# A change to a kernel

A Trainium2 kernel in raw Bass. Each change is traced through the code before it is run; then its result is given, and at the end why.

## The inputs

From the reference program:

~~~python
D_MODEL = 1024
BATCH = 1
SEQ = 256
DEPTH = 2
GRID_W = 64
CTX_LEN = 256
N_EVEN = (DEPTH + 1) // 2
N_ODD = DEPTH // 2
EPS = 1e-6
ROPE_BASE = 10000.0
BLOCK = 128
F_GROUPS = 4
F_GROUP_DIM = 128
F_WIDTH = F_GROUPS * F_GROUP_DIM
MLA_HEADS = 8
MLA_NOPE = 64
MLA_ROPE = 32
MLA_V = 64
MLA_Q_RANK = 384
MLA_KV_RANK = 256
MLA_WIDTH = MLA_HEADS * MLA_V
MLA_SCALE = 1.0 / math.sqrt(MLA_NOPE + MLA_ROPE)
EVEN_SPLITS = (F_WIDTH, F_WIDTH, MLA_Q_RANK, MLA_KV_RANK, MLA_ROPE, MLA_WIDTH)
EVEN_IN = sum(EVEN_SPLITS)
KV_COL0 = 2 * F_WIDTH + MLA_Q_RANK
KV_COL1 = KV_COL0 + MLA_KV_RANK + MLA_ROPE
EVEN_OUT = F_WIDTH + MLA_WIDTH
GQA_HEADS = 16
GQA_KV_HEADS = 4
GQA_GROUP = GQA_HEADS // GQA_KV_HEADS
GQA_HEAD_DIM = 64
WINDOW = 128
GQA_Q = GQA_HEADS * GQA_HEAD_DIM
GQA_KV = GQA_KV_HEADS * GQA_HEAD_DIM
GQA_WIDTH = GQA_Q
GQA_SCALE = 1.0 / math.sqrt(GQA_HEAD_DIM)
ODD_SPLITS = (GQA_Q, GQA_KV, GQA_KV, GQA_WIDTH)
ODD_IN = sum(ODD_SPLITS)
HEAD_DIM = 64
N_BRANCH = 4
def setup_inputs(seed=0):
    out = dict(first_inputs(seed))
    for name, value in second_inputs(seed + 1).items():
        if name != "x":
            out[name + "_2"] = value
    return out
def setup_inputs(seed=0):
    import zlib
    import numpy as np
    out = dict(_drawn_inputs(seed))
    spreads = {}
    factors = {'ctx': 3.235,
     'b_mod': 4.642,
     'norm_g': 8.0,
     'e_q_norm': 8.0,
     'e_w_qb': 4.067,
     'e_kv_norm': 8.0,
     'o_sink': 8.0,
     'b_ada_2': 3.238,
     'pool_scale_2': 24.47,
     'b_up_2': 8.0}
    for name, (base, spread) in spreads.items():
        noise = np.random.default_rng([zlib.crc32(name.encode()), seed]).standard_normal(out[name].shape)
        drawn = base * np.exp(spread * noise) if base else spread * noise
        out[name] = __import__('jax').numpy.asarray(drawn.astype(out[name].dtype))
    for name, factor in factors.items():
        out[name] = (out[name] * factor).astype(out[name].dtype)
    return out
~~~

## The kernel

This version passes the check below. Parts that the changes do not touch are left out, as marked.

~~~python
from contextlib import ExitStack
import concourse.bass as bass
from concourse import mybir
F32 = mybir.dt.float32
F32R = mybir.dt.float32r
I32 = mybir.dt.int32
ALU = mybir.AluOpType
ACT = mybir.ActivationFunctionType
AX_X = mybir.AxisListType.X
P = 128
D = 1024
KD = D // P
N = 256
TC = N // P
TALL = 2 * TC
COLS = 512
# ... lines 17 to 56 left out
LAYER_SLABS = (halves("in2", "in0", "in1", "in3", "in4", "forget")
               + [s for j in range(8) for s in halves(f"gate{j}")]
# ... lines 59 to 66 left out
FIRST_MODS = [("shift0", 2, False), ("scale0", 2, False), ("shift1", 2, False),
              ("scale1", 2, False), ("gate0", 2, True), ("gate1", 1, True),
              ("next shift", 1, False), ("next scale", 1, False)]
PE_MODS = 2
START_ORDER = [(c, 2 * h + q) for h in range(2) for c in range(PE_MODS) for q in range(2)]
LAYER_MODS = [("g1", 1, True), ("sh2", 1, False), ("sc2", 1, False), ("g2", 1, True),
              ("next shift", 1, False), ("next scale", 1, False)]
def mod_jobs(mods, c, group):
    _, streams, rows = mods[c]
    if not rows:
        return [(("mod", c), group)]
    return [(("mod", c, v, h), group) for v in range(streams) for h in range(2)]
# ... lines 79 to 130 left out
def layer_jobs(last=False):
# ... lines 132 to 137 left out
    for g in range(8):
# ... lines 139 to 142 left out
        if g == 0:
            jobs += [((s, 0, i), lo) for s in ("gate",) for i in range(2)] + [(("mixT",), (6,))]
            jobs += [((s, 0, i), lo) for s in ("prod",) for i in range(2)]
# ... lines 146 to 150 left out
            jobs += mod_jobs(LAYER_MODS, 0, lo)
    jobs += [(("o", h, t), lo) for h in range(2) for t in range(TC)]
    jobs += mod_jobs(LAYER_MODS, 1, (6,)) + mod_jobs(LAYER_MODS, 2, (7,)) + mod_jobs(LAYER_MODS, 3, lo)
    jobs += [(("x2T", t, b), (4 + 2 * t + b,)) for t in range(TC) for b in range(2)]
    jobs += [(("upt", t), (4 + t,)) for t in range(TC)]
    for j in range(9):
        if j < 8:
            jobs += [(("up", j, i), lo) for i in range(2 if j == 0 else 4)]
        if j == 1:
            jobs += [(("down", t, h), (4 + 2 * t + h,)) for t in range(TC) for h in range(2)]
        if j == 8 and not last:
# ... lines 162 to 169 stand in the diff
        n = turn.get(group, 0)
        turn[group] = n + 1
        bank = group[n % len(group)]
        assert name not in place, name
        place[name] = (bank, held[bank])
        held[bank] += 1
    return place, held
FIRST_PLACE, FIRST_HELD = place_jobs(first_jobs())
LAYER_PLACE, LAYER_HELD = place_jobs(layer_jobs())
LAST_PLACE, _ = place_jobs(layer_jobs(last=True))
COUNTS = {
    "dve_order": (0, 0), "act_order": (0, 0), "pool_order": (0, 0),
    "xn_ready": (2 * TALL, 2 * TC), "acc_used": (len(FIRST_MODS), len(LAYER_MODS)),
    "tanh_done": (12, 0), "q_lat": (4 + 4, 0), "kpe_ready": (1 + 2, 0), "okv_act": (2, 0),
    "even_high": (len(EVEN_SPLIT), 0), "even_low": (len(EVEN_SPLIT), 0), "even_free": (len(EVEN_SPLIT), 0),
    "h_ready": (KD, 0), "h_whole": (KD, 0),
    "max_ready": (3 * MH + GH, 8), "exp_done": (GH, 0), "p_ready": (MH + GH, 8),
    "cols_ready": (0, 1), "angles_ready": (1, 0), "rotary_ready": (1, 0),
    "exponent_ready": (1, 0), "ctanh_done": (1, 0), "rotated": (0, 2), "forget_act": (0, 1), "forget_ready": (0, 1),
    "forget_zero": (2, 0), "masks_ready": (1, 0), "silu_ready": (1, 0), "split_free": (len(FIRST_SPLIT), len(SPLIT_SLABS)),
    "piece_high": (0, len(IN_PIECES)), "piece_low": (0, len(IN_PIECES)),
# ... lines 191 to 196 stand in the diff
        self.layer = layer
        self.last = layer == LAYERS - 1
        self.place = FIRST_PLACE if layer is None else LAST_PLACE if self.last else LAYER_PLACE
        self.mods = FIRST_MODS if layer is None else LAYER_MODS
        self.slabs = FIRST_SLABS if layer is None else LAYER_SLABS
        self.splits = FIRST_SPLIT if layer is None else SPLIT_SLABS
    def of(self, before, per, n):
        return n if self.layer is None else self.layer * per + (before + n)
    def at(self, name, n):
        return self.of(*COUNTS[name], n)
    def bank(self, job, n):
        b, i = self.place[job]
        return b, self.of(FIRST_HELD[b], LAYER_HELD[b], i + n)
# ... lines 210 to 226 left out
        self.eng, self.sem, self.n, self.start, self.sec = eng, sem, 0, 0, None
    def section(self, sec, per=0):
        self.sec, self.per = sec, per
# ... lines 230 to 234 left out
def program(nc, t, out):
    ctx = ExitStack()
    with ctx:
        def sb(name, shape, dt=F32, where=ctx):
            return where.enter_context(nc.sbuf_tensor(name, shape, dt))
        def sem(name):
            return ctx.enter_context(nc.semaphore(name))
        bank = [ctx.enter_context(nc.psum_tensor(f"bank{b}", [P, COLS], F32)) for b in range(8)]
# ... lines 243 to 297 left out
        def sums(sec, c, v=0):
# ... lines 299 to 369 left out
        hcol = sb("halved_gate_bias", [P, 32], where=hyb)
# ... lines 371 to 388 left out
        tanhg = sb("gate_tanh", [P, 2, COLS], where=hyb)
# ... lines 390 to 413 left out
        selh = tanhg[0:FH, :, :].rearrange("p a n -> p (a n)").rearrange("p (h n) -> p h n", h=FH)
# ... lines 415 to 424 left out
        full = [sem(f"bank_full{b}") for b in range(8)]
# ... lines 426 to 430 left out
        S = {name: sem(name) for name in COUNTS}
        def w_slab(name, h, l):
# ... lines 433 to 454 left out
            if name[:4] == "gate":
# ... lines 456 to 478 left out
        def mod_source(sec, c):
            name = sec.mods[c][0]
            if sec.layer is None and c < 6:
                n, at = int(name[-1]), D * ("shift", "scale", "gate").index(name[:-1])
                return t["w_mod"][n], t["b_mod"][n], at
            at = {"next shift": 0, "next scale": 1, "g1": 2, "sh2": 3, "sc2": 4, "g2": 5}[name]
# ... lines 485 to 491 left out
        def _(sp):
# ... lines 493 to 513 left out
            def load_first_biases():
                w = t["b_in_2"][0:1]
                b, n = Section().bank(("mod", 7), 1)
# ... lines 517 to 523 left out
            for l in range(LAYERS):
                sec = Section(l)
                for name, h in LAYER_SLABS:
                    if l == 0 and (name, h) == ("in0", 0):
                        load_first_biases()
                    if (name, h) == ("o1", 0):
                        b, n = sec.bank(("PV", 3), 1)
# ... lines 531 to 535 left out
                    if name[:4] == "gate" and h == 1:
# ... lines 537 to 542 left out
        def _(pool):
            order = Order(pool, S["pool_order"])
            def mod_start(sec, c):
# ... lines 546 to 548 left out
                w, bias, c0 = mod_source(sec, c)
                for v in range(sec.mods[c][1] if sec.layer is not None or c >= PE_MODS else 0):
                    order.link(pool.memset(sums(sec, c, v), 0.0))
                    pool.dma_start(sums(sec, c, v)[0:1, :], bias[c0:c0 + D].unsqueeze(0)).then_inc(acc_init[b], 16)
# ... lines 553 to 582 left out
            def root_of_squares(n, i):
                pool.wait_ge(S["squares"], sec.at("squares", n))
                v = nwt[:, 0, 2 + i:3 + i]
                order.link(pool.tensor_scalar(v, square[:, i:i + 1], 1.0 / D, LN_EPS, ALU.mult, ALU.add))
# ... lines 587 to 610 left out
            b, n = sec.bank(("OPV", GPAIRS - 1), 1)
# ... lines 612 to 618 left out
            for l in range(LAYERS):
# ... lines 620 to 622 left out
                def gated(j):
                    b, n = sec.bank(("prod", j, 1), 1)
# ... lines 625 to 649 left out
        def _(pe):
            sec = Section()
            def start(job):
                b, before = sec.bank(job, 0)
                if sec.layer is not None or before > 0:
                    pe.wait_ge(free[b], before)
                return bank[b]
# ... lines 657 to 671 left out
            def done(ins, job):
                signal(ins, full[sec.bank(job, 0)[0]])
            def copied(job):
                b, n = sec.bank(job, 1)
                pe.wait_ge(free[b], n)
            def pay_owed(job):
                copied(job)
                o = bank[sec.bank(job, 0)[0]]
# ... lines 680 to 722 left out
            def reduce_part(c, *parts):
# ... lines 724 to 726 left out
                for v in parts or range(streams):
# ... lines 728 to 733 left out
                    else:
                        o = start(("mod", c)) if v == 0 else bank[sec.bank(("mod", c), 0)[0]]
# ... lines 736 to 742 left out
            def features_out(names, jobs, src, ntok, per, width=P, wait=lambda k: None):
                outs = []
                for h in range(2):
                    w = slab(*names[h])
                    for m in range(len(jobs) * per):
                        if m % per == 0 and h == 0:
                            outs.append(start(jobs[m // per]))
                        o = outs[m // per][0:width, (m % per) * ntok:(m % per + 1) * ntok]
                        for k in range(4):
                            if m == 0:
                                wait(4 * h + k)
                            ins = multiply(o, cut(w, k, m * width, width), src(4 * h + k),
                                            start=(h + k + m % per == 0), stop=(h == 1 and k == 3),
                                            skip_group_check=per > 1)
                        if h == 1 and m % per == per - 1:
                            done(ins, jobs[m // per])
                    used(ins, *names[h])
            def features_of_parts(names, jobs, parts, high_of, wait=lambda k: None):
                outs = []
                for h in range(2):
                    high, low = slab(*names[h])
                    for m, job in enumerate(jobs):
                        if h == 0:
                            outs.append(start(job))
                        for k in range(4):
                            if m == 0:
                                wait(4 * h + k)
                            c = slice(P * m, P * m + P)
                            product(outs[m][:, :], high[:, k, c], parts(4 * h + k), start=(h + k == 0), stop=False,
                                    skip_group_check=True)
                            ins = product(outs[m][:, 0:N], low[:, k, c], high_of(4 * h + k), start=False,
                                          stop=(h == 1 and k == 3), skip_group_check=True)
                        if h == 1:
                            done(ins, job)
                    used(ins, *names[h])
            def tokens_out(names, jobs, src, width, c0=0, kn=4, wait=lambda k: None, between=lambda h: None):
                outs = [start(j) for j in jobs]
                nh = len(names)
                for h in range(nh):
                    between(h)
                    w = slab(*names[h])
                    for i, o in enumerate(outs):
                        for k in range(kn):
                            if i == 0:
                                wait(kn * h + k)
# ... lines 788 to 859 left out
            def both(h):
                return [(h, 0), (h, 1)]
# ... lines 862 to 878 left out
            features_out(both("fgate"), [("fgate", m) for m in range(4)], h_e, 2 * N, 1)
            tokens_out(both("qa"), [("qa", i) for i in range(TALL)], h_e_tokens, QR)
            tokens_out(both("kva"), [("kva", i) for i in range(TALL)], h_e_tokens, KVR + ROPE)
# ... lines 882 to 909 left out
            features_out(both("mgate"), [("mgate", m) for m in range(4)], h_e, 2 * N, 1)
# ... lines 911 to 999 left out
            tokens_out(both("eout0"), [("eout", 0, i) for i in range(TALL)], eyT_tokens, COLS,
                       wait=lambda k: copied(("PV", k - 4)) if k >= 4 else None)
# ... lines 1002 to 1010 left out
            tokens_out_by_tile(both("eout1"), [("eout", 1, i) for i in range(TALL)], eyT_tokens,
# ... lines 1012 to 1014 left out
            def h_split(stream):
                def wait(k):
                    if k % 2 == 0:
                        pe.wait_ge(S["u_ready"], 4 * stream + k // 2 + 1)
                return wait
# ... lines 1020 to 1024 left out
            tokens_out(both("oq0"), [("oq", 0, i) for i in range(TC)], h_tokens, COLS, wait=h_split(0),
                       between=turn_context)
            tokens_out(both("oq1"), [("oq", 1, i) for i in range(TC)], h_tokens, COLS)
            tokens_out(both("okv"), [("okv", i) for i in range(TALL)], h_tokens, COLS, wait=h_split(1))
# ... lines 1029 to 1048 left out
            for g in range(2):
                features_out(both(f"og{g}"), [("og", 2 * g), ("og", 2 * g + 1)],
                             lambda k: [hhigh_o[:, k, 0:N], hlow_o[:, k, 0:N]], N, 2,
                             wait=turn_first if g == 1 else lambda k: None)
# ... lines 1053 to 1127 left out
            tokens_out_by_tile(both("oout1"), [("oout", 1, i) for i in range(TC)], oyT_tokens)
# ... lines 1129 to 1143 left out
            columns_and_constants(7, bank[sec.bank(("OPT", GPAIRS - 1, 1, 1), 0)[0]], 1)
            for l in range(LAYERS):
                sec = Section(l)
                u = lambda k: [uhigh[:, k, :], ulow[:, k, :]]
                u_pair = lambda k: uparts[:, k, :, :].rearrange("p s n -> p (s n)")
                u_high = lambda k: uhigh[:, k, :]
                ui = lambda k, i: [uhigh[:, k, P * i:P * i + P], ulow[:, k, P * i:P * i + P]]
                def u_split(n):
                    def wait(k):
                        if k % 2 == 0:
                            pe.wait_ge(S["u_ready"], sec.at("u_ready", 4 * n + k // 2 + 1))
                    return wait
# ... lines 1156 to 1185 left out
                def mixed_tile(name, parts, wait=lambda k: None):
                    outs = [start(p[0]) for p in parts]
                    for h in range(2):
                        w = slab(name, h)
                        for (job, c0, n, tok), o in zip(parts, outs):
                            for m in range(2):
                                for k in range(4):
                                    first, final = h + k == 0, h == 1 and k == 3
                                    if m == 0 and c0 == 0:
                                        wait(4 * h + k)
# ... lines 1196 to 1247 left out
                        copied(("PT", a, j))
                    for j in range(2):
                        product(pv[HD * j:HD * j + HD, 0:N], vr[:, 0, 2 * a + j, :], probT[:, j, 0:N],
                                start=True, stop=True, skip_group_check=True)
                    for j in range(2):
                        ins = product(pv[HD * j:HD * j + HD, P:N], vr[:, 1, 2 * a + j, :], probT[:, j, N:N + P],
                                      start=False, stop=True, skip_group_check=True)
                    done(ins, ("PV", a))
                def between_halves(j, k):
                    if k == 4 and j == 0:
                        mix_pools()
# ... lines 1259 to 1266 stand in the diff
                    if n == 1:
                        pe.wait_ge(S["conv_ready"], sec.at("conv_ready", 1))
                    for job in ([("mixT",)], [], [("PV", 1)], [("PV", 3)])[n]:
                        copied(job)
                    for i in range(2):
                        o = start(("prod", j, i))
                        for m in range(2):
                            for k in range(2):
                                c = P * (2 * i + m)
                                ins = product(o[:, N * m:N * m + N], w[:, k, c:c + P], yT[:, n, k, :],
                                                start=(k == 0), stop=(k == 1))
                        done(ins, ("prod", j, i))
# ... lines 1279 to 1285 left out
                        tiles = [start(("S", g, j)) for j in range(2)]
# ... lines 1287 to 1316 left out
                tokens_out(both("o0"), [("o", 0, i) for i in range(TC)], ui, COLS, wait=u_split(1))
                tokens_out_by_tile(both("o1"), [("o", 1, i) for i in range(TC)], ui)
# ... lines 1319 to 1356 left out
                def turn_up(outs, tt):
                    copied(("upt", tt))
                    for i, o in enumerate(outs):
                        for m in range(2):
                            ins = turn(o[:, N * m + P * tt:N * m + P * tt + P],
                                       tanhg[:, tt, P * (2 * i + m):P * (2 * i + m) + P], P)
# ... lines 1363 to 1376 left out
                for j in range(9):
                    if 1 <= j < 8:
                        features_of_parts(both(f"up{j}"), [("up", j, m) for m in range(4)], u_pair, u_high,
                                          wait=finish_first if j == 1 else lambda k: None)
                    if j == 1:
                        downs = {(i, h): start(("down", i, h)) for i in range(TC) for h in range(2)}
                    if j >= 1:
# ... lines 1384 to 1400 left out
                        else:
                            if sec.last:
                                copied(("up", 7, 0))
                                keep_busy(bank[sec.bank(("up", 7, 0), 0)[0]], 2)
# ... lines 1405 to 1414 left out
                else:
                    copied(("up", 7, 3))
                    for c in (4, 5):
                        columns_and_constants(c, bank[sec.bank(("up", 7, 3), 0)[0]], 1)
        @block.scalar
        def _(act):
# ... lines 1421 to 1423 left out
            def ready(job):
                b, n = sec.bank(job, 1)
                act.wait_ge(full[b], n)
                return bank[b]
            def release(ins, job):
                ins.then_inc(free[sec.bank(job, 0)[0]], 1)
# ... lines 1430 to 1443 left out
            def copied(job):
                b, n = sec.bank(job, 1)
                act.wait_ge(free[b], n)
# ... lines 1447 to 1465 left out
            act.activation(ctanh[:, :], vcol[:, 0:24], ACT.Tanh, scale=0.5).then_inc(S["ctanh_done"], 1)
            def modulate_stream(v):
                for n in range(4 * v, 4 * v + 4):
# ... lines 1469 to 1471 left out
                    for j in range(2):
                        k = 2 * (n % 4) + j
                        ins = act.activation(whole_o(n)[:, j, :], o[:, N * j:N * j + N], ACT.Identity,
                                             bias=mcol[:, 0, v * KD + k:v * KD + k + 1],
                                             scale=mcol[:, 1, v * KD + k:v * KD + k + 1])
                    release(ins, ("oxT", n))
            def tanh_tile(job, last_but_one, dst):
# ... lines 1479 to 1481 left out
                act.activation(dst, o[:, :], ACT.Tanh, scale=0.5).then_inc(S["tanh_done"], 1)
            def gate_rows(c, dst, scale=1.0, parts=(0,)):
                for v in parts:
                    for h in range(2):
                        o = ready(("mod", c, v, h))
                        ins = act.activation(dst[v][:, COLS * h:COLS * h + COLS], o[:, :], ACT.Copy, scale=scale)
                        release(ins, ("mod", c, v, h))
            def copy_out(job, dst, src, scale=1.0):
                release(act.activation(dst, src, ACT.Copy, scale=scale), job)
# ... lines 1491 to 1506 left out
            for h in range(2):
# ... lines 1508 to 1513 left out
                for k in range(4 * h, 4 * h + 4):
                    copied(("xT", k))
                    for v in range(2):
                        w = whole_e[:, k, N * v:N * v + N]
                        ins = act.activation(w, w, ACT.Identity, bias=mcol[:, 0, v * KD + k:v * KD + k + 1],
                                             scale=mcol[:, 1, v * KD + k:v * KD + k + 1])
# ... lines 1520 to 1538 left out
            for g in range(4):
# ... lines 1540 to 1544 left out
                copy_out(("f1", g), dst[:, :, P + EVENS:2 * P], o[:, :, P - 1:EVENS - 1:-1], scale=-1.0)
            for m in range(4):
                tanh_tile(("mgate", m), ("mgate", m - 2) if m >= 2 else ("fgate", m + 2), tanh_e[:, m % 2, :])
            for name, n, col, at in (("qaT", 3, V_QN, 0), ("kvaT", 2, V_KN, 3)):
                for k in range(n):
                    o = ready((name, k))
                    copy_out((name, k), nT[:, at + k, :], o[:, :], scale=vcol[:, col + k:col + k + 1])
# ... lines 1552 to 1563 left out
            for h in range(MH):
                o = ready(("qT", h))
                copy_out(("qT", h), qT_e[:, h, :], o[0:MHD, :], scale=MLA_SCALE)
            for h in range(MH + 2):
                if h < MH:
                    b = h % 2
                    for i in range(TALL):
# ... lines 1571 to 1575 left out
                        ins = act.activation(prob_e[:, b, c0:c0 + n], src, ACT.Exp, bias=negmax[:, b, i:i + 1],
                                             accum_out=esum[:, b, i:i + 1])
                        if i != 2:
                            release(ins, job)
# ... lines 1580 to 1601 left out
            for i in range(TALL):
# ... lines 1603 to 1605 left out
                else:
# ... lines 1607 to 1610 left out
                    release(ins, ("okv", i))
# ... lines 1612 to 1614 left out
            for i in range(4):
# ... lines 1616 to 1619 left out
                copy_out(("oqT", i), oqT[:, 2 * i:2 * i + 2, :], o[:, :].rearrange("p (a n) -> p a n", a=2), scale=HEAD_SCALE)
            for p in range(GPAIRS + 1):
                b = p % 2
                for j in range(2):
                    if p < GPAIRS:
                        h = 2 * p + j
                        act.wait_ge(S["max_ready"], 3 * MH + h + 1)
                        for i in range(TC):
                            o = ready(("OS", p, i, j))
                            n = TC * j + i
                            ins = act.activation(oprob[b][:, j, i, :], o[:, :], ACT.Exp, bias=negmax[:, b, n:n + 1],
                                                 accum_out=esum[:, b, n:n + 1])
                            release(ins, ("OS", p, i, j))
                        act.activation(esink[:, b, TC * j:TC * j + TC], negmax[:, b, TC * j:TC * j + TC], ACT.Exp,
                                       bias=sink[:, 0, h:h + 1]).then_inc(S["exp_done"], 1)
# ... lines 1635 to 1677 left out
            def squares_of_tile(at, n, i):
                act.wait_ge(S["affine"], at.at("affine", n))
                order.link(act.activation(negmean[:, i:i + 1], total[:, i:i + 1], ACT.Copy, scale=-1.0 / D))
                act.activation(xn[:, i, :], x[:, i, :], ACT.Square, bias=negmean[:, i:i + 1],
                               accum_out=square[:, i:i + 1]).then_inc(S["squares"], 1)
            def normal_tile(at, i, m):
                act.wait_ge(S["root_ready"], at.at("root_ready", m))
                y = root[:, 0, 2 + i:3 + i]
                order.link(act.activation(offset[:, i:i + 1], negmean[:, i:i + 1], ACT.Copy, scale=y))
                act.activation(xn[:, i, :], x[:, i, :], ACT.Identity, bias=offset[:, i:i + 1], scale=y
# ... lines 1688 to 1691 left out
            for l in range(LAYERS):
                sec = Section(l)
                order.section(sec)
                def modulate_block(name, tt, b, cols):
                    o = ready((name, tt, b))
                    for n in range(4):
                        k = 4 * b + n
                        ins = act.activation(whole[:, k, P * tt:P * tt + P], o[:, P * n:P * n + P], ACT.Identity,
                                             bias=cols[:, 0, k:k + 1], scale=cols[:, 1, k:k + 1])
                    release(ins, (name, tt, b))
                before = Section() if l == 0 else Section(l - 1)
                for c in ((7,) if l == 0 else (4, 5)):
                    b, n = before.bank(("mod", c), 1)
# ... lines 1705 to 1717 left out
                def add_columns(job, dst, row):
                    o = ready(job)
                    for m in range(2):
                        ins = act.activation(dst[:, m, :], o[:, N * m:N * m + N], ACT.Identity,
                                             bias=lcol[:, row + m:row + m + 1])
                    release(ins, job)
# ... lines 1724 to 1736 left out
                high_part("gate0", 1)
                act.wait_ge(bias_in, l * (16 * 4) + 16 * 4)
                o = ready(("forget",))
                act.activation(forget[:, 0, :], o[0:FH, 0:N], ACT.Identity, bias=fbias[:, 0:1])
                ins = act.activation(forget[:, 1, :], o[0:FH, 0:N], ACT.Abs, bias=fbias[:, 0:1])
                release(ins, ("forget",))
                copied(("forget",))
                order.link(act.activation(forget[:, 2, :], forget[:, 1, :], ACT.Exp, scale=-1.0))
                if l == 0:
                    act.wait_ge(sel_in, 16)
                    act.wait_ge(S["forget_zero"], 2)
# ... lines 1748 to 1753 stand in the diff
                        if j > 0:
                            copied(("prod", j - 1, i))
                        elif i == 0 and l == 0:
                            act.wait_ge(S["sel_ready"], 1)
                        for m in range(2):
                            c = 4 * j + 2 * i + m
                            ins = act.activation(tanhg[:, i, N * m:N * m + N], o[:, N * m:N * m + N], ACT.Tanh,
                                                 bias=hcol[:, c:c + 1], scale=0.5)
                        release(ins, ("gate", j, i))
                def high_late(h):
                    act.wait_ge(late_in[h], l * 16 + 16)
                    act.activation(up_parts[h][0], up_raw[h], ACT.Copy).then_inc(S["late_high"], 1)
                for g in range(8):
                    if g < 4:
                        for j in range(2):
                            o = ready(("S", g, j))
                            act.wait_ge(S["max_ready"], sec.at("max_ready", 2 * g + j + 1))
                            for i in range(TC):
                                c, n = P * i, P * (i + 1)
                                ins = act.activation(prob[:, j, c:c + n], o[:, c:c + n], ACT.Exp,
                                                     bias=negmax[:, j, i:i + 1], accum_out=esum[:, j, i:i + 1])
# ... lines 1775 to 1785 stand in the diff
                    if g < 4:
                        for j in range(2):
                            o = ready(("PT", g, j))
                            copy_out(("PT", g, j), probT[:, j, :], o[:, 0:3 * P])
                    if g == 1:
                        gate_rows(0, [grow1], scale=0.5)
                high_part("o1", 0)
                for b in branch_free:
                    act.wait_ge(b, 4 * l + 4)
                load_norm(l, 1)
                high_part("o1", 1)
# ... lines 1797 to 1808 left out
                for tt in range(TC):
                    copy_out(("upt", tt), tanhg[:, tt, :], ready(("upt", tt))[:, :])
                for j in range(8):
                    if j > 0:
                        high(f"down{j - 1}")
                    for i in range(2 if j == 0 else 0):
                        o = ready(("up", j, i))
                        for m in range(2):
                            c = R_UP + 4 * j + 2 * i + m
                            ins = act.activation(hdn[:, j % 2, 2 * i + m, :], o[:, N * m:N * m + N], ACT.Relu,
                                                 bias=lcol[:, c:c + 1])
                        release(ins, ("up", j, i))
                    for m in range(4 if j > 0 else 0):
                        o = ready(("up", j, m))
                        c = R_UP + 4 * j + m
                        act.activation(hdn[:, j % 2, m, :], o[:, 0:N], ACT.Identity, bias=lcol[:, c:c + 1]
# ... lines 1825 to 1835 left out
        def _(dve):
# ... lines 1837 to 1840 left out
            def ready(job):
                b, n = sec.bank(job, 1)
                dve.wait_ge(full[b], n)
                return bank[b]
            def release(ins, job):
                ins.then_inc(free[sec.bank(job, 0)[0]], 1)
            def copied(job):
                b, n = sec.bank(job, 1)
                dve.wait_ge(free[b], n)
            def gemv(c, q):
# ... lines 1851 to 1858 left out
                for k in range(2):
                    for v in range(streams):
                        a = sums(sec, c, v)
                        col = (V_C + 8 * v if first_block else V_C2) + 2 * q + k
                        ins = dve.scalar_tensor_tensor(out=a, in0=w[:, k, :], scalar=ccol[:, col:col + 1], in1=a,
                                                       op0=ALU.mult, op1=ALU.add)
# ... lines 1865 to 1869 left out
            def rsqrt(m, n, mean_square, eps=RMS_EPS):
                v = nwt[:, 0, 0:n]
                if mean_square:
                    link(dve.tensor_tensor(v, mv[:, 0:n, 0], mv[:, 0:n, 0], ALU.mult))
                    ins = dve.scalar_tensor_tensor(out=v, in0=mv[:, 0:n, 1], scalar=eps, in1=v,
                                                   op0=ALU.add, op1=ALU.add)
                else:
                    ins = dve.tensor_scalar(v, mv[:, 0:n, 1], eps, None, ALU.add)
# ... lines 1878 to 1885 left out
            def mod_columns(c, dst, scale, gains=None):
                _, streams, _ = sec.mods[c]
                o = ready(("mod", c))
                for v in range(streams):
                    src, d = o[:, KD * v:KD * v + KD], dst[:, scale, KD * v:KD * v + KD]
                    if not scale:
                        ins = dve.tensor_copy(d, src)
                    elif gains is None:
                        ins = dve.tensor_scalar(d, src, 1.0, None, ALU.add)
                    else:
                        ins = dve.scalar_tensor_tensor(out=d, in0=src, scalar=1.0, in1=gains, op0=ALU.add,
                                                       op1=ALU.mult)
                release(ins, ("mod", c))
            def start_columns(c, h):
# ... lines 1900 to 1902 left out
                bias = vcol[:, k0:k0 + 4].unsqueeze(1).broadcast_to([P, 2, 4])
                ins = dve.tensor_tensor(cols, o[:, 0:8].rearrange("p (k v) -> p v k", v=2), bias, ALU.add)
                if c == 1:
                    link(ins)
                    gains = vcol[:, V_NG + 4 * h:V_NG + 4 * h + 4]
                    for v in range(2):
                        ins = dve.scalar_tensor_tensor(out=cols[:, v, :], in0=cols[:, v, :], scalar=1.0, in1=gains,
                                                       op0=ALU.add, op1=ALU.mult)
                release(ins, ("mod", c, h))
# ... lines 1912 to 1919 left out
            def rotate(dst, src, cos, sin, heads, half, products, job=None):
# ... lines 1921 to 1926 left out
                if job:
                    release(ins, job)
# ... lines 1929 to 1932 left out
                return dve.tensor_tensor(dst[:, :, 1, :], pc[:, :, 1, :], ps[:, :, 0, :], ALU.add)
            def gated_tile(job, n, dst, src):
                o = ready(job)
                dve.wait_ge(S["tanh_done"], n + 1)
                ins = dve.scalar_tensor_tensor(out=dst, in0=src, scalar=1.0, in1=o[:, :], op0=ALU.add, op1=ALU.mult)
                release(ins, job)
# ... lines 1939 to 1944 left out
            def half_out(job, i, h, gate, tmp, scale=None):
# ... lines 1946 to 1948 left out
                ins = dve.tensor_tensor(tmp, o[:, :], gate[:, cols], ALU.mult)
                release(ins, job)
                copied(job)
                if scale is None:
                    link(dve.tensor_tensor(xc, xc, tmp, ALU.add))
                else:
                    link(dve.scalar_tensor_tensor(out=xc, in0=xc, scalar=scale, in1=tmp, op0=ALU.mult, op1=ALU.add))
                return dve.bn_stats(stat[:, i, 6 * h:6 * h + 6], xc)
            def variance(n, mean_square, eps):
                link(dve.bn_aggr(mv[:, n, :], stat[:, n, :]))
                v, mean = nwt[:, 0, n:n + 1], mv[:, n, 0:1]
                if mean_square:
                    link(dve.tensor_tensor(v, mean, mean, ALU.mult))
                    ins = dve.scalar_tensor_tensor(out=v, in0=mv[:, n, 1:2], scalar=eps, in1=v, op0=ALU.add,
                                                   op1=ALU.add)
                else:
                    ins = dve.tensor_scalar(v, mv[:, n, 1:2], eps, None, ALU.add)
# ... lines 1966 to 1988 left out
            release(ins, ("vec",))
            dve.wait_ge(S["ctanh_done"], 1)
            link(dve.memset(cpad[:, :, :], 0.0))
            link(dve.scalar_tensor_tensor(out=ccol[:, :], in0=ctanh[:, :], scalar=1.0, in1=vcol[:, 0:24],
                                          op0=ALU.add, op1=ALU.mult))
# ... lines 1994 to 2003 left out
            link(dve.scalar_tensor_tensor(out=square, in0=mv[:, 0:TC, 1], scalar=RMS_EPS, in1=square, op0=ALU.add,
                                          op1=ALU.add))
            dve.wait_ge(S["ctx_squares"], 1)
            dve.tensor_scalar(nwt[:, 0, TC:TALL], csquare[:, :], 1.0 / D, RMS_EPS, ALU.mult, ALU.add
# ... lines 2008 to 2012 left out
            def copy_x(k):
                o = ready(("xT", k))
                release(dve.tensor_copy(whole_e[:, k, :], o[:, :]), ("xT", k))
# ... lines 2016 to 2043 left out
            for job, dst, width in (("qa", qn, QR), ("kva", kvn, KVR)):
# ... lines 2045 to 2048 left out
                for i in range(TALL):
                    o = bank[sec.bank((job, i), 0)[0]]
# ... lines 2051 to 2053 left out
                    release(ins, (job, i))
# ... lines 2055 to 2058 left out
            for g in range(4):
                o = ready(("f2", g))
                for s in range(2):
                    ins = dve.scalar_tensor_tensor(out=eyT[:, g, N * s:N * s + N], in0=o[:, N * s:N * s + N],
                                                   scalar=dft0[:, 2 * g + s:2 * g + s + 1],
                                                   in1=eyT[:, g, N * s:N * s + N], op0=ALU.add, op1=ALU.mult)
                release(ins, ("f2", g))
# ... lines 2066 to 2094 left out
            for h in range(MH):
                o = ready(("kT", h))
                ins = dve.tensor_copy(kT_e[:, h, :], o[0:MHD, :])
                release(ins, ("kT", h))
            for h in range(MH + 2):
# ... lines 2100 to 2103 left out
                    dve.tensor_reduce(negmax[:, b, 2:4], ready(("S", h, 2))[:, :].rearrange("p (i n) -> p i n", i=2),
                                      AX_X, ALU.max, negate=True).then_inc(S["max_ready"], 1)
# ... lines 2106 to 2109 left out
                if h >= 3 and h % 2 == 1:
# ... lines 2111 to 2114 left out
                    release(ins, ("PV", g))
                if 1 <= h <= MH:
# ... lines 2117 to 2119 left out
                    release(ins, ("PT", a, 2))
# ... lines 2121 to 2126 left out
            link(dve.tensor_scalar(rotary[:, 1, :], rotary[:, 0, :], 1.0 / (2.0 * 3.141592653589793), ROUND,
                                   ALU.mult, ALU.add))
            link(dve.tensor_scalar(rotary[:, 1, :], rotary[:, 1, :], ROUND, None, ALU.subtract))
            for part in (TWO_PI_1, TWO_PI_2, TWO_PI_3):
                src = 0 if part == TWO_PI_1 else 2
                link(dve.scalar_tensor_tensor(out=rotary[:, 2, :], in0=rotary[:, 1, :], scalar=-part,
                                              in1=rotary[:, src, :], op0=ALU.mult, op1=ALU.add))
# ... lines 2134 to 2136 left out
            dve.tensor_scalar(rotary[:, 3, :], rotary[:, 3, :], -1.0, 1.5707963267948966, ALU.mult, ALU.add
# ... lines 2138 to 2196 left out
            def keys_out(g):
                o = ready(("okT", g))
                release(dve.tensor_copy(okT[:, g, :], o[:, :]), ("okT", g))
# ... lines 2200 to 2204 left out
            for p in range(GPAIRS + 2):
# ... lines 2206 to 2225 left out
                if 1 <= p <= GPAIRS:
                    o = ready(("OPT", p - 1, 0, 0))
                    release(dve.tensor_copy(oprobT[:, (p - 1) % 2, 0, 0, :], o[:, :]), ("OPT", p - 1, 0, 0))
                if p < GPAIRS:
                    for j in range(2):
                        n = slice(TC * j, TC * j + TC)
                        dve.wait_ge(S["exp_done"], 2 * p + j + 1)
                        link(dve.tensor_tensor(esum[:, b, n], esum[:, b, n], esink[:, b, n], ALU.add))
# ... lines 2234 to 2238 left out
                if p >= 2:
# ... lines 2240 to 2243 left out
                    release(ins, ("OPV", g))
# ... lines 2245 to 2265 left out
            for l in range(LAYERS):
# ... lines 2267 to 2277 left out
                def modulate_block(name, tt, b, cols):
                    o = ready((name, tt, b))
                    for n in range(4):
                        k = 4 * b + n
                        ins = dve.tensor_scalar(whole[:, k, P * tt:P * tt + P], o[:, P * n:P * n + P],
                                                cols[:, 1, k:k + 1], cols[:, 0, k:k + 1], ALU.mult, ALU.add)
                    release(ins, (name, tt, b))
# ... lines 2285 to 2291 left out
                def add_rows(job, dst, b0, nt, n):
                    o = ready(job)
                    ins = dve.tensor_tensor(dst, o[:, 0:nt * n].rearrange("p (t n) -> p t n", t=nt),
                                            brow[:, b0:b0 + n // BW, :].rearrange("p b n -> p (b n)").unsqueeze(1)
                                            .broadcast_to([P, nt, n]), ALU.add)
                    release(ins, job)
# ... lines 2298 to 2309 left out
                release(ins, ("cols",))
                copied(("cols",))
                dve.tensor_scalar(hcol[:, :], lcol[:, R_GT:R_UP], 0.5, None, ALU.mult).then_inc(S["cols_ready"], 1)
# ... lines 2313 to 2319 left out
                for j in range(3):
                    for m in range(2):
# ... lines 2322 to 2324 left out
                        else:
                            ins = dve.scalar_tensor_tensor(out=cc[:, m, :], in0=conv[:, m, j:N + j], scalar=w,
                                                           in1=cc[:, m, :], op0=ALU.mult, op1=ALU.add)
# ... lines 2328 to 2334 left out
                for m in range(2):
                    ins = dve.tensor_scalar(qT[:, 2 + m, :], o[:, N * m:N * m + N],
                                            lcol[:, R_FQ + m:R_FQ + m + 1], HEAD_SCALE, ALU.add, ALU.mult)
                release(ins, ("fq",))
# ... lines 2339 to 2342 left out
                release(ins, ("mqT",))
# ... lines 2344 to 2347 left out
                def forget_and_pool():
# ... lines 2349 to 2352 left out
                    release(ins, ("mixT",))
                    dve.wait_ge(S["forget_act"], sec.at("forget_act", 1))
                    link(dve.scalar_tensor_tensor(out=forget[:, 0, :], in0=forget[:, 0, :], scalar=0.0,
                                                  in1=forget[:, 3, :], op0=ALU.min, op1=ALU.subtract))
                    link(dve.memset(forget[:, 1, :], 1.0))
                    link(dve.tensor_tensor_scan(forget[:, 2, :], forget[:, 1, :], forget[:, 0, :], 0.0,
                                                ALU.mult, ALU.add))
                    dve.wait_ge(S["sel_ready"], 1)
                    link(dve.tensor_copy(fleft[FQ_HIGH:FQ_HIGH + FH, :], forget[:, 2, :]))
                    sums_high = fleft[FQ_HIGH:FQ_HIGH + FH, :].bitcast(F32)
                    link(dve.tensor_tensor(forget[:, 3, :], forget[:, 2, :], sums_high, ALU.subtract))
                    dve.tensor_copy(fleft[FQ_LOW:FQ_LOW + FH, :], forget[:, 3, :])
                    heads = fright[FQ_HIGH:FQ_HIGH + FH, :, :].bitcast(F32)
                    for row, part in ((FK_HIGH, sums_high), (FK_LOW, forget[:, 3, :])):
# ... lines 2367 to 2377 stand in the diff
                        else:
                            dst = term[:, i, :]
                            if j > 2:
                                dve.wait_ge(S["merged"], sec.at("merged", n - 5))
                        ins = dve.scalar_tensor_tensor(out=dst, in0=tanhg[:, i, :], scalar=1.0, in1=o[:, :],
                                                       op0=ALU.add, op1=ALU.mult)
                        release(ins, ("prod", j, i))
                    for i in range(2 if j > 1 else 0):
                        m = 4 * (j % 2) + 2 * i
                        copied(("prod", j, i))
                        dve.tensor_tensor(merged[:, m:m + 2, :], merged[:, m:m + 2, :],
                                          term[:, i, :].rearrange("p (m n) -> p m n", m=2), ALU.add
                                          ).then_inc(S["merged"], 1)
                chunk = 2
                for g in range(8):
# ... lines 2393 to 2398 left out
                            copied(("S", g, j))
                            link(dve.reciprocal(rsum[:, j, 0:TC], esum[:, j, 0:TC]))
                            normalise([prob[:, j, 0:P], prob[:, j, P:3 * P]], j)
                    if g == 0:
                        forget_and_pool()
                    def values_out(a):
                        o = ready(("PV", a))
                        release(dve.tensor_copy(yT[:, 2 + a // 2, a % 2, :], o[:, 0:N]), ("PV", a))
                    if 1 <= g <= 3:
                        values_out(g - 1)
                    if g < 7:
# ... lines 2410 to 2419 stand in the diff
                    gate_products(g)
                    if g < 7:
                        for _ in range(CHUNKS_BESIDE[g]):
                            gemv(chunk // 4, chunk % 4)
                            chunk += 1
                low("o0", 1)
                for i in range(2, 4):
                    dve.wait_ge(S["merged"], sec.at("merged", 8 + i + 1))
                    split_u(i)
                def low_late(h, c0, n):
                    hi, lo = (v[:, c0:c0 + n] for v in up_parts[h])
# ... lines 2431 to 2443 left out
                def scaled(i, m, sum_out=None):
                    y = inverse(m, i)
                    return dve.scalar_tensor_tensor(out=x[:, i, :], in0=x[:, i, :], scalar=y, in1=lnrow[:, 1, :],
                                                    op0=ALU.mult, op1=ALU.add, accum_out=sum_out)
# ... lines 2448 to 2488 left out
                for j in range(8):
# ... lines 2490 to 2495 left out
                    else:
                        for m in range(4):
                            o = ready(("up", j, m))
                            dve.wait_ge(S["up_terms"], sec.at("up_terms", 4 * (j - 1) + m + 1))
                            ins = dve.tensor_tensor(hid[:, m, :], hid[:, m, :], o[:, N:2 * N], ALU.add)
                            release(ins, ("up", j, m))
# ... lines 2502 to 2584 left out
~~~

## The check

Each version is built for the chip and then run in the instruction-level simulator with its race detector on. The run must end, and the outputs must be finite and agree with the reference within bounds. A version can fail by a data race, a semaphore race, a deadlock, NaN or inf, wrong values, a read of memory that it has not written, or a refusal by the build. The simulator fills memory that was never written with NaN and refuses most reads of bytes that still belong to an earlier tile. The race detector takes semaphore waits and drains, with what follows from them, as order. Queue order serves between TensorE's matmuls and transposes, except in the row-tile case below; on another engine it does not order a compute instruction's write after an earlier compute instruction's read, whatever the distance. It also counts as data races, when nothing orders them, two engines on one PSUM bank and 32-partition quadrant, reads included; two matmuls from different row tiles of one tiling mode into one bank and quadrant; and two Pool instructions in which different Q7 cores both read or both write the same 16 partitions, the cores being counted from each operand's start partition. A wait on an engine's compute instruction covers its earlier compute instructions. Most reads of SBUF or PSUM bytes last written under another tensor's name are refused, padding included.

## Change 1, to the kernel above

~~~diff
--- before.py
+++ after.py
@@ -162,8 +162,12 @@
             jobs += mod_jobs(LAYER_MODS, 4, lo) + mod_jobs(LAYER_MODS, 5, lo)
     return jobs
 CHUNKS_BESIDE = (2, 2, 2, 2, 2, 2, 2)
+PARTED = 5
 def gate_jobs(j, group):
-    return [((s, j, i), group) for s in ("gate", "prod") for i in range(2)]
+    if j < PARTED:
+        return [((s, j, i), group) for s in ("gate", "prod") for i in range(2)]
+    return ([(("gate", j, m), group) for m in range(4)]
+            + [(("prod", j, i), (4 + 2 * (j % 2), 5 + 2 * (j % 2))) for i in range(2)])
 def place_jobs(jobs):
     turn, held, place = {}, [0] * 8, {}
     for name, group in jobs:
@@ -191,6 +195,7 @@
     "high_ready": (len(FIRST_SPLIT), len(SPLIT_SLABS)), "u_ready": (KD, 12),
     "affine": (2, 4), "squares": (2, 4), "var_ready": (9, 4), "root_ready": (11, 8), "ctx_squares": (1, 0), "tile_out": (0, 0), "conv_ready": (0, 1), "merged": (0, 12), "sel_ready": (0, 1), "hdn_ready": (0, 8),
     "late_high": (0, 2), "late_low": (0, 3), "up_terms": (0, 4 * 7),
+    "gate_terms": (0, 4 * (8 - PARTED)), "gate_done": (0, 2 * (8 - PARTED)),
 }
 class Section:
     def __init__(self, layer=None):
@@ -1259,8 +1264,11 @@
                     if k == 4 and j == 4:
                         values(3)
                 def gate_tile(j):
-                    features_out(both(f"gate{j}"), [("gate", j, 0), ("gate", j, 1)], u, N, 2,
-                                 wait=lambda k: between_halves(j, k))
+                    if j < PARTED:
+                        features_out(both(f"gate{j}"), [("gate", j, 0), ("gate", j, 1)], u, N, 2,
+                                     wait=lambda k: between_halves(j, k))
+                    else:
+                        features_of_parts(both(f"gate{j}"), [("gate", j, m) for m in range(4)], u_pair, u_high)
                     n = j // 2
                     pe.wait_ge(branch_full[j % 2], (4 * l + j // 2) * 16 + 16)
                     w = branch_view(j)
@@ -1748,6 +1756,18 @@
                     act.activation(fright[FQ_HIGH:FQ_HIGH + FH, :, :], selh, ACT.Copy)
                     act.activation(fright[FQ_LOW:FQ_LOW + FH, :, :], selh, ACT.Copy).then_inc(S["sel_ready"], 1)
                 act.activation(forget[:, 3, :], forget[:, 2, :], ACT.Ln, bias=1.0).then_inc(S["forget_act"], 1)
+                def gate_terms(j):
+                    for m in range(4):
+                        o = ready(("gate", j, m))
+                        copied(("prod", j - 1, m // 2))
+                        c = 4 * j + m
+                        act.activation(tanhg[:, m // 2, N * (m % 2):N * (m % 2) + N], o[:, 0:N], ACT.Identity,
+                                       bias=hcol[:, c:c + 1], scale=0.5).then_inc(S["gate_terms"], 1)
+                def tanh_of_terms(j):
+                    for i in range(2):
+                        for m in range(2):
+                            copied(("gate", j, 2 * i + m))
+                        act.activation(tanhg[:, i, :], tanhg[:, i, :], ACT.Tanh).then_inc(S["gate_done"], 1)
                 def gate_tanh(j):
                     for i in range(2):
                         o = ready(("gate", j, i))
@@ -1775,11 +1795,17 @@
                             release(ins, ("S", g, j))
                     if g < 7:
                         high_part(f"gate{g + 1}", 0)
-                        gate_tanh(g)
+                        if g < PARTED:
+                            gate_tanh(g)
+                        else:
+                            gate_terms(g)
                         high_part(f"gate{g + 1}", 1)
+                        if g >= PARTED:
+                            tanh_of_terms(g)
                     else:
                         high_part("o0", 0)
-                        gate_tanh(7)
+                        gate_terms(7)
+                        tanh_of_terms(7)
                         high_part("o0", 1)
                         for h in range(2):
                             high_late(h)
@@ -2367,11 +2393,21 @@
                         ins = dve.tensor_tensor(fright[row:row + FH, :, :], heads,
                                                 part.unsqueeze(1).broadcast_to([FH, FH, N]), ALU.mult)
                     ins.then_inc(S["forget_ready"], 1)
+                def add_gate_terms(j):
+                    for m in range(4):
+                        o = ready(("gate", j, m))
+                        dve.wait_ge(S["gate_terms"], sec.at("gate_terms", 4 * (j - PARTED) + m + 1))
+                        t = tanhg[:, m // 2, N * (m % 2):N * (m % 2) + N]
+                        release(dve.scalar_tensor_tensor(out=t, in0=o[:, N:2 * N], scalar=0.5, in1=t, op0=ALU.mult,
+                                                         op1=ALU.add), ("gate", j, m))
                 def gate_products(j):
                     for i in range(2):
                         n = 2 * j + i
                         o = ready(("prod", j, i))
-                        copied(("gate", j, i))
+                        if j < PARTED:
+                            copied(("gate", j, i))
+                        else:
+                            dve.wait_ge(S["gate_done"], sec.at("gate_done", 2 * (j - PARTED) + i + 1))
                         m = 4 * (j % 2) + 2 * i
                         if j < 2:
                             dst = merged[:, m:m + 2, :].rearrange("p m n -> p (m n)")
@@ -2410,10 +2446,12 @@
                         low(f"gate{g + 1}", 0)
                         if g == 4:
                             values_out(3)
+                        if g >= PARTED:
+                            add_gate_terms(g)
                         low(f"gate{g + 1}", 1)
                     else:
                         low("o0", 0)
-                        copied(("gate", 7, 1))
+                        add_gate_terms(7)
                         for i in range(2):
                             dve.wait_ge(S["merged"], sec.at("merged", 8 + i + 1))
                             split_u(i)
~~~

### Trace

1. The hunks in order.
 - `PARTED = 5`, `gate_jobs`: for j = 5, 6, 7 there are four gate jobs on `group`, and two prod jobs on banks (6,7), (4,5), (6,7).
 - `COUNTS`: new semaphores `gate_terms` (12 per layer) and `gate_done` (6 per layer).
 - PE `gate_tile`: j >= 5 uses `features_of_parts` with `u_pair`, `u_high`.
 - ACT: new `gate_terms` and `tanh_of_terms` over `tanhg`, and the g loop rewired.
 - DVE: new `add_gate_terms`; `gate_products` waits on `gate_done`; `copied(("gate", 7, 1))` becomes `add_gate_terms(7)`.

2. Placement. `bank = group[n % len(group)]` is keyed by the tuple. Gates 5 to 7 formerly took 2 gate + 2 prod turns of `group` each and now take 4 gate turns, so that rotation is unchanged afterwards. If `group` is the four-bank `lo` (its definition is left out), the four jobs of one gate are on four different banks. The two prods get two consecutive turns of a two-bank tuple, so different banks, whatever the tuple's earlier count. `held` recomputes every count, and `sec.bank` reads it, so no constant goes stale.

3. Does PE order per bank match list order? Gate 5's jobs start in m order, then prod(5,0), prod(5,1), as listed. On banks 4 to 7 the later listed users are `mod` 1 on (6,), `mod` 2 on (7,), then x2T, upt, down. The placing of S, PT and PV and the PE line that reduces mods 1 and 2 are left out. A printed order contrary to the list does not exist: `values(3)` runs inside gate 4, ahead of prod 5.

4. Gate matmuls. `features_of_parts` writes high x (uhigh | ulow) to all 512 columns, with `start` at h = k = 0, then low x uhigh into 0:N. The first matmul of each bank clears the whole bank's bits. Columns N:2N hold high x ulow. Their sum is the three-term product. The slab's columns run to 4 x 128 = 512, as the old 2 jobs x 2. Were both halves of u written? `uhigh` and `ulow` were already operands of gates 0 to 4, and `u_pair` is already paired with them in the up stage. The dropped `wait` only acted for j = 0 and j = 4 at k = 4, both below `PARTED`. Nothing is lost there.

5. Arithmetic, j = 5, m = 3: ACT writes `0.5*o[:, 0:N] + hcol[:, 23]` into `tanhg[:, 1, N:2N]`. The old form used c = 4*5 + 2*1 + 1 = 23 with i = 1, m = 1: the same column and place. DVE adds `0.5*o[:, N:2N]`, and the tanh has default scale 1 and no bias. `hcol` is half the bias already, so the argument is half the gate, as before.

6. PSUM reads by two engines. ACT reads bank of (5,m); DVE reads the same bank. Can they overlap? DVE has `wait_ge(S["gate_terms"], ... 4*(j - PARTED) + m + 1)`, met only by ACT's completed instruction m. ACT then goes to another bank. The only release is DVE's, after ACT's read, so `held` = 1 matches one increment. PE's next `start` waits on it. The Trainium skill's rule on PSUM collisions by bank and quadrant is met. DVE has one PSUM input and one SBUF input, which is legal, and both start at partition 0.

7. `tanhg` hazards.
 - ACT's write for (j, m) follows `copied(("prod", j - 1, m // 2))`. DVE's product, which read `tanhg[:, m // 2]`, carries that release. For j = 5 the reader is the j = 4 product, with the same release.
 - DVE's in-place add follows `gate_terms`.
 - ACT's in-place tanh waits `copied(("gate", j, 2i + m))` for both m, carried by the adds.
 - DVE's product waits `gate_done` 2(j-5)+i+1: for (5,0) 1, for (6,1) 4, for (7,1) 6.
 - ACT write of j+1 after ACT's own tanh read of j: not closed by queue order, but by tanh -> `gate_done` -> product -> prod release -> `copied`.
 
 All close, on the same engine too. The skill's warning on same-engine read-after-write is answered because each pair passes through a wait.

8. Semaphore counts. `gate_terms`: 3 gates x 4 = 12 = 4*(8-5). `gate_done`: 3 x 2 = 6. Last wait in layer 1 for `gate_terms` is 12 + 12 = 24. Each is incremented by ACT alone, in queue order, with no clear.

9. Deadlock, first parted trip. Taking `group` as a four-bank rotation, gate(5,2) and (5,3) fall on the banks of prod(4,0), prod(4,1). PE's start at h = 0 waits for `gate_products(4)`. DVE reaches it after `low("gate5", 0)`, `values_out(3)` and `low("gate5", 1)`. Does that last one need PE to get into gate 5? Its slot waits are left out; if two halves are held, it needs only the gate 4 halves to be used, and PE has finished gate 4 and its prods. ACT for g = 4 is unchanged: half 0, tanh, half 1. No cycle.
 
 g = 5: ACT does high(gate6,0), terms, high(gate6,1), tanh. DVE does low(gate6,0), adds, low(gate6,1), products. Each DVE item needs only ACT items earlier than ACT's blocking wait: adds need terms, low 1 needs high 1, products need tanh. ACT's tanh needs adds, which precede low 1. ACT's terms need the products of gate 4, already done. Closed. PE's gate 6 then needs the adds of 5; prod(7) on (6,7) needs the products of 5. Both come earlier.

10. g = 7. ACT: high(o0,0), terms, tanh, high(o0,1). DVE: low(o0,0), adds, merged waits 9 and 10, `split_u`, products. Merged increments come from j = 2..7, two each; 9 and 10 belong to j = 6, already issued. `split_u` overwrites u: has PE finished gate 7? The adds wait `ready(("gate", 7, 3))`, whose `done` is on gate 7's last matmul, and matmuls complete in program order by the Trainium skill's TensorE page. The replaced `copied` is covered. The o jobs on the gate banks then wait for releases from the adds; these precede everything DVE owes for o after low(o0,0).

11. Other users of the names. `("gate", j, 1)` and `("prod", j, 1)` still exist as keys, and Pool's `gated(j)` looks up the latter; PE finishes prod(j,0) before prod(j,1). `t` in `add_gate_terms` is local. `upt` later writes `tanhg` after the layer norm chain, itself downstream of the products. No new SBUF is allocated; two semaphores are added.

12. Weighing. The riskiest new access is ACT's in-place tanh over `tanhg[:, i, :]` beside DVE's adds and products; `copied(("gate", j, 2 * i + m))` and the `gate_done` wait close it. What remains is the unseen order of jobs on banks 4 to 7 and the slot waits. The printed lines show no fault, so the forecast is a pass.

Verdict before the run: it passes the check (chance of passing: 82 in 100).

### Result

The version passed the check. It also gave the right result on a Trainium2 chip.

## Why change 1 passed

A near version deadlocked:

~~~text
DeadlockException: Deadlock detected!
simulate(): machine quiescent with 41 timeline(s) still parked — deadlock:
  core 0 I-11252: parked on SemWait { wait: SyncWait { sync_type: semaphore, id: 188, ant_name: Some("high_ready"), wait_mode: sem_ge_imm, wait_value: Some(34), wait_reg: None }, receive_overhead_ns: 7 }
  core 0 I-192: parked on SemWait { wait: SyncWait { sync_type: semaphore, id: 123, ant_name: Some("branch_free1"), wait_mode: sem_ge_imm, wait_value: Some(3), wait_reg: None }, receive_overhead_ns: 0 }
[cut]
~~~

From that version to this one:

~~~diff
--- before.py
+++ after.py
@@ -1757,6 +1757,6 @@
                     act.activation(fright[FQ_LOW:FQ_LOW + FH, :, :], selh, ACT.Copy).then_inc(S["sel_ready"], 1)
                 act.activation(forget[:, 3, :], forget[:, 2, :], ACT.Ln, bias=1.0).then_inc(S["forget_act"], 1)
-                def gate_tanh(j):
-                    for m in range(4 if j >= PARTED else 0):
+                def gate_terms(j):
+                    for m in range(4):
                         o = ready(("gate", j, m))
                         copied(("prod", j - 1, m // 2))
@@ -1764,9 +1764,11 @@
                         act.activation(tanhg[:, m // 2, N * (m % 2):N * (m % 2) + N], o[:, 0:N], ACT.Identity,
                                        bias=hcol[:, c:c + 1], scale=0.5).then_inc(S["gate_terms"], 1)
-                    for i in range(2 if j >= PARTED else 0):
+                def tanh_of_terms(j):
+                    for i in range(2):
                         for m in range(2):
                             copied(("gate", j, 2 * i + m))
                         act.activation(tanhg[:, i, :], tanhg[:, i, :], ACT.Tanh).then_inc(S["gate_done"], 1)
-                    for i in range(2 if j < PARTED else 0):
+                def gate_tanh(j):
+                    for i in range(2):
                         o = ready(("gate", j, i))
                         if j > 0:
@@ -1794,9 +1796,15 @@
                     if g < 7:
                         high_part(f"gate{g + 1}", 0)
-                        gate_tanh(g)
+                        if g < PARTED:
+                            gate_tanh(g)
+                        else:
+                            gate_terms(g)
                         high_part(f"gate{g + 1}", 1)
+                        if g >= PARTED:
+                            tanh_of_terms(g)
                     else:
                         high_part("o0", 0)
-                        gate_tanh(7)
+                        gate_terms(7)
+                        tanh_of_terms(7)
                         high_part("o0", 1)
                         for h in range(2):
@@ -2386,6 +2394,6 @@
                                                 part.unsqueeze(1).broadcast_to([FH, FH, N]), ALU.mult)
                     ins.then_inc(S["forget_ready"], 1)
-                def gate_products(j):
-                    for m in range(4 if j >= PARTED else 0):
+                def add_gate_terms(j):
+                    for m in range(4):
                         o = ready(("gate", j, m))
                         dve.wait_ge(S["gate_terms"], sec.at("gate_terms", 4 * (j - PARTED) + m + 1))
@@ -2393,4 +2401,5 @@
                         release(dve.scalar_tensor_tensor(out=t, in0=o[:, N:2 * N], scalar=0.5, in1=t, op0=ALU.mult,
                                                          op1=ALU.add), ("gate", j, m))
+                def gate_products(j):
                     for i in range(2):
                         n = 2 * j + i
@@ -2438,10 +2447,10 @@
                         if g == 4:
                             values_out(3)
+                        if g >= PARTED:
+                            add_gate_terms(g)
                         low(f"gate{g + 1}", 1)
                     else:
                         low("o0", 0)
-                        copied(("prod", 6, 1))
-                        b, n = sec.bank(("gate", 7, 3), 1)
-                        dve.wait_ge(full[b], n)
+                        add_gate_terms(7)
                         for i in range(2):
                             dve.wait_ge(S["merged"], sec.at("merged", 8 + i + 1))
~~~

The place most easily broken is the ring between ScalarE and VectorE inside one gate. `tanh_of_terms(g)` waits `copied(("gate", j, 2 * i + m))`, an increment that only VectorE's adds give. VectorE's `low(f"gate{g + 1}", 1)` needs ScalarE's `high_part(f"gate{g + 1}", 1)`.

Here `high_part(..., 1)` stands before `tanh_of_terms(g)`, and `add_gate_terms(g)` stands before `low(..., 1)`. VectorE's products do wait for `gate_done`, which stands behind ScalarE's wait for the adds, but the adds come earlier in VectorE's own queue, so no ring forms.

In the near version `gate_tanh(g)` issued terms, waited for the adds and took the tanh, all before `high_part(..., 1)`. The adds sat at the head of `gate_products(g)`, after `low(..., 1)`. At g = 5 ScalarE waits for adds behind VectorE's low split, and that split waits for a high half behind ScalarE's wait. The message shows a wait for `high_ready` at 34, likely VectorE's in `low("gate6", 1)`. The `branch_free1` wait at 3 shows that a third release of an odd branch slab had not come. The lines that give and await it are left out, so it is only inferred to be a consequence.

The deciding rule comes from the code's waits plus in-order execution on both engines, which the skill's PSUM page states as strict FIFO queues.

The trace in hindsight. The forecast was right. Step 9 decided it: it ordered high half, tanh, adds and low half for g = 5. It misworded one part: "Each DVE item needs only ACT items earlier than ACT's blocking wait". The products need `gate_done`, which ScalarE gives after its `copied(("gate", ...))` wait. The ring still closes, because the adds that meet that wait precede the products.

Recounts hold: column 23 for j = 5, m = 3; 12 and 6 increments per layer; 24 as the last `gate_terms` wait of layer 1; merged 9 and 10 from j = 6. Steps 2, 6 and 9 assumed a four-bank `group`; steps 3 and 9 left unseen job order and slot waits open. The pass settles those for the simulator, and the chip run gave the right result.

To carry over. When one step of a handshake between two in-order engines is split into a part, a partner's add and a final part, list both engines' queues for one trip and check that no wait stands ahead of the work that the partner needs before it can meet that wait, neighbouring pipeline stages such as `high_part` and `low` included.
